# A change to a kernel

A Trainium2 kernel in raw Bass. Each change is traced through the code before it is run; then its result is given, and at the end why.

## The inputs

From the reference program:

~~~python
D_MODEL = 1024
BATCH = 1
SEQ = 2048
DEPTH = 1
CHUNK = 64
Q_BLOCK = 128
N_MEM = 256
EPS = 1e-6
ROPE_THETA = 500000.0
SB_HEADS = 8
SB_HEAD_DIM = D_MODEL // 16
SB_WIDTH = SB_HEADS * SB_HEAD_DIM
DF_HEADS = 4
DF_QK_DIM = D_MODEL // 32
DF_V_DIM = 2 * DF_QK_DIM
DF_WIDTH = DF_HEADS * DF_V_DIM
DF_ROT_DIMS = DF_QK_DIM // 4
MEM_HEADS = 4
MEM_HEAD_DIM = D_MODEL // 16
MEM_WIDTH = MEM_HEADS * MEM_HEAD_DIM
MIX_WIDTH = SB_WIDTH + DF_WIDTH + MEM_WIDTH
PROJ_SIZES = (SB_WIDTH, SB_WIDTH, SB_WIDTH, SB_WIDTH,
              2 * DF_HEADS * DF_QK_DIM, 2 * DF_HEADS * DF_QK_DIM,
              DF_WIDTH, DF_WIDTH,
              MEM_WIDTH, MEM_WIDTH)
PROJ_WIDTH = sum(PROJ_SIZES)
kernel_name = 'hymba_stickbreak_diffattn_memxattn_block'
_drawn_inputs = setup_inputs
def setup_inputs(seed: int = 0) -> dict:
    key = jax.random.key(seed)
    ks = jax.random.split(key, 12)
    f32 = jnp.float32
    x = jax.random.normal(ks[0], (BATCH, SEQ, D_MODEL), f32)
    mem = jax.random.normal(ks[1], (BATCH, N_MEM, D_MODEL), f32)
    offset = jax.random.randint(ks[2], (BATCH, 1), 0, 4096, dtype=jnp.int32)
    positions = (offset + jnp.arange(SEQ, dtype=jnp.int32)[None, :]).astype(jnp.int32)
    w_in = jax.random.normal(ks[3], (DEPTH, D_MODEL, PROJ_WIDTH), f32) * D_MODEL ** -0.5
    w_mem_kv = jax.random.normal(ks[4], (DEPTH, D_MODEL, 2 * MEM_WIDTH), f32) * D_MODEL ** -0.5
    w_out = jax.random.normal(ks[5], (DEPTH, MIX_WIDTH, D_MODEL), f32) * MIX_WIDTH ** -0.5
    g_pre = 1.0 + 0.02 * jax.random.normal(ks[6], (DEPTH, D_MODEL), f32)
    g_post = 1.0 + 0.02 * jax.random.normal(ks[7], (DEPTH, D_MODEL), f32)
    g_mem = 1.0 + 0.02 * jax.random.normal(ks[8], (DEPTH, D_MODEL), f32)
    g_subln = 1.0 + 0.02 * jax.random.normal(ks[9], (DEPTH, DF_V_DIM), f32)
    df_lambda = 0.1 * jax.random.normal(ks[10], (DEPTH, 4, DF_QK_DIM), f32)
    return {'x': x, 'mem': mem, 'positions': positions, 'w_in': w_in, 'w_mem_kv': w_mem_kv,
            'w_out': w_out, 'g_pre': g_pre, 'g_post': g_post, 'g_mem': g_mem,
            'g_subln': g_subln, 'df_lambda': df_lambda}
def setup_inputs(seed=0):
    import zlib
    import numpy as np
    out = dict(_drawn_inputs(seed))
    spreads = {}
    factors = {'g_post': 4.056, 'g_mem': 8.0, 'g_subln': 5.688, 'df_lambda': 4.744}
    for name, (base, spread) in spreads.items():
        noise = np.random.default_rng([zlib.crc32(name.encode()), seed]).standard_normal(out[name].shape)
        drawn = base * np.exp(spread * noise) if base else spread * noise
        out[name] = __import__('jax').numpy.asarray(drawn.astype(out[name].dtype))
    for name, factor in factors.items():
        out[name] = (out[name] * factor).astype(out[name].dtype)
    return out
~~~

## The kernel

This version passes the check below. Parts that the changes do not touch are left out, as marked.

~~~python
from contextlib import ExitStack
import math
import numpy as np
import concourse.bass as bass
from concourse import mybir
F32 = mybir.dt.float32
F32R = mybir.dt.float32r
BF16 = mybir.dt.bfloat16
I32 = mybir.dt.int32
ACT = mybir.ActivationFunctionType
ALU = mybir.AluOpType
AXX = mybir.AxisListType.X
P = 128
D = 1024
S = 2048
DC = D // P
SB = S // P
TQ = 512
NT = S // TQ
# ... lines 20 to 25 left out
WIDE, NARROW = 256, 128
# ... lines 27 to 35 left out
SB_STEPS = [(t, kb, max(0, kb - 4 * t)) for t in range(NT) for kb in range(4 * t + 4)]
N_ST = len(SB_STEPS)
SB_LAST = {t: max(i for i, s in enumerate(SB_STEPS) if s[0] == t) for t in range(NT)}
Z_BANK = (0, 1, 2, 3, 6)
SB_LEAD = 5
SB_PROJECT = ((0, 2, 5), (0, 3, 14), (1, 0, 28), (1, 1, 36))
SB_SPLIT = 20
SB_MULS = [i for i, s in enumerate(SB_STEPS) if s[1] > 0]
DF_STEPS = [(t, kb, max(0, kb - 4 * t), m) for t in range(NT) for kb in range(4 * t + 4) for m in range(2)]
N_DF = len(DF_STEPS)
DF_UNITS = []
for _t in range(NT):
    DF_UNITS += [("max", _t, j, m, c, min(TQ, (4 * _t + j + 1) * P - c * TQ))
                 for j in range(4) for m in range(2) for c in range(_t + 1)]
    DF_UNITS += [("row", _t, 0, m, 0, 0) for m in range(2)]
N_UN = len(DF_UNITS)
def df_unit_range(t):
    idx = [u for u, x in enumerate(DF_UNITS) if x[1] == t]
# ... lines 54 to 63 stand in the diff
def df_order(final):
# ... lines 65 to 71 stand in the diff
        n = 8 * (t + 1)
        units = list(range(*df_unit_range(t + 1))) if t + 1 < NT else []
        body, rows = units[:-2], units[-2:]
        room = max(n - 4, 1)
        for k in range(n):
            out.append(("s", step))
            take = -(-len(body) // max(room - k, 1)) if body else 0
            out += [("u", body.pop(0)) for _ in range(min(take, len(body)))]
            if k == n - 2:
                out += [("u", r) for r in rows]
            if step:
                out.append(("p", step - 1))
            out += DF_AT.get(step, []) + (DF_NEXT.get(step, []) if not final else [])
            if t:
                out += [(e, t - 1) for e, at in (("f", 1), ("l", 3), ("g", 5)) if k == at]
            if final and t == NT - 1 and k >= 8 and k % 3 == 2:
# ... lines 88 to 94 stand in the diff
    ctx = ExitStack()
    with ctx:
        def sb(name, shape, dt, stack=ctx):
            return stack.enter_context(nc.sbuf_tensor(name, shape, dt))
        def sem(name):
            return ctx.enter_context(nc.semaphore(name))
        def dram(name, shape):
            return nc.dram_tensor(name, shape, F32, kind="Internal").ap()
        v_scr = dram("v_scr", (SB_H + DF_H, S, HD))
        gate_scr = dram("gate_scr", (S, D))
        y_scr = dram("y_scr", (S, D))
        rot_scr = dram("rot_scr", (2, P, S))
        ident = sb("ident", [P, P], F32)
        negtri = sb("negtri", [P, P], F32R)
        rotperm = sb("rotperm", [P, P], F32)
        ident_b = sb("ident_b", [P, P], BF16)
        sb_mask = sb("sb_mask", [P, P], BF16)
        df_mask_kq = sb("df_mask_kq", [P, P], BF16)
# ... lines 113 to 121 left out
        ring = sb("ring", [P, 6, TQ], F32)
        v1 = sb("v1", [P, SB, HD + 1], F32)
        acc = sb("acc", [P, 2, 4, HD], F32)
        ps = ctx.enter_context(nc.psum_tensor("ps", [P, 8, 512], F32))
        with ExitStack() as first:
# ... lines 127 to 153 left out
            with ExitStack() as a:
                df_s = [sb(f"df_s{m}", [P, S], F32R, a) for m in range(2)]
                df_m = [sb(f"df_m{m}", [P, S], F32R, a) for m in range(2)]
# ... lines 157 to 167 left out
        mem_x, mem_h, mem_g = (ring[:, 2 * i:2 * i + 2, :].rearrange("p a b -> p (a b)") for i in range(3))
# ... lines 169 to 177 left out
        hi_tmp, lo_tmp = spare[:, 0], spare[:, 1]
        cos_c = w_raw[:, DC * NARROW:DC * NARROW + TQ]
        sin_c = w_raw[:, DC * NARROW + TQ:DC * NARROW + 2 * TQ]
        def col(k, u, n=1):
            return small[:, 8 + 8 * k + 4 * u:8 + 8 * k + 4 * u + n]
        const_in, const_ok = sem("const_in"), sem("const_ok")
        x_in = [sem("x_in0"), sem("x_in1")]
        x_sq, x_var, x_ln, x_y0, x_nr, h_rows = (sem(n) for n in ("x_sq", "x_var", "x_ln", "x_y0", "x_nr", "h_rows"))
        ht_ps, ht_hi_ok, ht_lo_ok = sem("ht_ps"), sem("ht_hi_ok"), sem("ht_lo_ok")
        w_raw_in, w_hi_ok, w_lo_ok, w_free = sem("w_raw_in"), sem("w_hi_ok"), sem("w_lo_ok"), sem("w_free")
        vg_ps, vg_ok, vg_e, vg_ch = sem("vg_ps"), sem("vg_ok"), sem("vg_e"), sem("vg_ch")
        vg_out = [sem("vg_out0"), sem("vg_out1")]
        pos_in, trig_ch, trig_val, trig_out = sem("pos_in"), sem("trig_ch"), sem("trig_val"), sem("trig_out")
        sp_ps, sp_act, sp_dve = sem("sp_ps"), sem("sp_act"), sem("sp_dve")
        sb_z, sb_e, sb_ln, sb_sp, sb_hi, sb_lo, sb_cum, sb_w, sb_o, sb_acc, sb_ch = (
            sem("sb_" + n) for n in ("z", "e", "ln", "sp", "hi", "lo", "cum", "w", "o", "acc", "ch"))
        sb_zero = sem("sb_zero")
        sb_v, sb_yout = [sem("sb_v0"), sem("sb_v1")], [sem("sb_yout0"), sem("sb_yout1")]
        mm_in, mm_sq, mm_ch, mm_ln, mm_y0, mm_h, mm_ps, mm_hi, mm_lo, mm_kv, mm_ka, mm_kd = (
            sem("mm_" + n) for n in ("in", "sq", "ch", "ln", "y0", "h", "ps", "hi", "lo", "kv", "ka", "kd"))
        m_pj, m_qhi, m_qlo = sem("m_pj"), sem("m_qhi"), sem("m_qlo")
        m_s, m_mx, m_nm, m_p, m_t, m_pt, m_o, m_rc, m_y = (
            sem("m_" + n) for n in ("s", "mx", "nm", "p", "t", "pt", "o", "rc", "y"))
# ... lines 201 to 208 stand in the diff
        df_win = sem("df_win")
        df_v = [sem("df_v0"), sem("df_v1")]
        df_yout = [sem("df_yout0"), sem("df_yout1")]
        pool_go = sem("pool_go")
        lam_ch, lam_e = sem("lam_ch"), sem("lam_e")
        wo_in, wo_hi_ok, wo_lo_ok, gpost_in = [sem("wo_in0"), sem("wo_in1")], sem("wo_hi_ok"), sem("wo_lo_ok"), sem("gpost_in")
        o_in, o_xr, o_out = ([sem(f"o_{n}{u}") for u in range(2)] for n in ("in", "xr", "out"))
        o_yg, o_tps, o_thi, o_tlo, o_ps, o_sq, o_ch, o_var, o_ln, o_y0, o_nr, o_n, o_fin = (
            sem("o_" + n) for n in ("yg", "tps", "thi", "tlo", "ps", "sq", "ch", "var", "ln", "y0", "nr", "n", "fin"))
        block = ctx.enter_context(nc.Block())
        y_rows = y_scr.rearrange("(t j p) n -> t p j n", j=4, p=P)
        v_rows = v_scr.rearrange("h (b p) d -> h p b d", p=P)
        w_raw_n = w_raw[:, 0:DC * NARROW]
        @block.sync
        def _(sp):
            for one in (ht_ps, *vg_out, sb_o, sb_acc, *sb_yout, df_t1, df_t2, df_o, df_mx, df_fin, *df_yout, df_pl_p):
                sp.sem_inc(one, 1)
# ... lines 226 to 243 left out
            with sp.Fori(0, N_V) as c:
                sp.wait_ge(w_lo_ok, c * DC + DC)
                sp.dma_start(w_raw[:], w_wide[c + 1]).then_inc(w_raw_in, 16)
                for b in range(8):
                    sp.wait_ge(vg_ok, c * 8 + (8 + b + 1))
                    for r in range(2):
                        sp.dma_start(v_rows[bass.ds(c * 4, 4), :, 2 * b + r, :].rearrange("h p d -> p h d"),
                                     ring[:, b % 2, r * WIDE:(r + 1) * WIDE].rearrange("p (h d) -> p h d", h=4)
                                     ).then_inc(vg_out[b % 2], 16)
            def store_gates(c):
                for b in range(8):
                    sp.wait_ge(vg_ok, c * 8 + (N_V * 8 + 8 + b + 1))
                    for r in range(2):
                        s = (2 * b + r) * P
                        sp.dma_start(gate_scr[s:s + P, bass.ts(c, WIDE)],
                                     ring[:, b % 2, r * WIDE:(r + 1) * WIDE]).then_inc(vg_out[b % 2], 16)
# ... lines 260 to 306 left out
            def load_cos_sin(h, n):
                sp.wait_ge(df_t1, 1 + h * NT + n)
                sp.wait_ge(df_t2, 1 + h * NT + n)
                for q, dst in enumerate((cos_c, sin_c)):
# ... lines 311 to 363 left out
        def _(pe):
# ... lines 365 to 394 left out
            def project(c, n, bank, done, part=None):
                for dc in range(DC) if part is None else range(2 * part, 2 * part + 2):
# ... lines 397 to 404 left out
                if part in (None, 3):
# ... lines 406 to 423 left out
            def sb_sums(h, i):
                j0 = SB_STEPS[i % N_ST][2]
                pe.wait_ge(sb_lo, h * N_ST + (i + 1))
                for part in (sp_hi, ring_r):
                    mm = pe.matmul(ps[:, Z_BANK[i % 5], j0 * P:TQ], negtri[:], part[:, i % 4, j0 * P:TQ], start=False, stop=True,
                                   skip_group_check=True)
                mm.then_inc(sb_cum, 1)
            def sb_values(h, i):
# ... lines 432 to 438 left out
                for j in range(j0, 4):
                    mm = pe.matmul(ps[:, 4 + i % 2, j * (HD + 1):(j + 1) * (HD + 1)], ring[:, 4 + i % 2, j * P:(j + 1) * P],
# ... lines 441 to 443 left out
            def sb_slot(h, i, more):
                for ahead, n, at in SB_PROJECT:
                    if at <= i < at + 4 and (more or not ahead):
                        if i == at:
# ... lines 448 to 450 left out
                        project(h + (C_SB + ahead), n, 7, sp_ps, i - at)
# ... lines 452 to 499 left out
            for p in range(2):
# ... lines 501 to 508 left out
                for i in range(SB + 2):
# ... lines 510 to 520 left out
                    if 1 <= i <= SB:
# ... lines 522 to 524 left out
                        for ab in range(4):
                            mm = pe.transpose(ps[:, 4 + k % 2, ab * P:(ab + 1) * P], ring[:, k % 2, ab * P:(ab + 1) * P], ident[:])
                        mm.then_inc(m_t, 1)
                    if i >= 2:
                        k = i - 2
                        pe.wait_ge(m_y, max(0, p * SB + k - 1))
                        pe.wait_ge(m_pt, p * SB + k + 1)
                        for a in range(2):
                            for b in range(2):
                                mm = pe.matmul(ps[:, 6 + k % 2, a * HD:(a + 1) * HD], ring[:, 2 + k % 2, (2 * a + b) * P:(2 * a + b + 1) * P],
                                               vm[:, b, (2 * p + a) * HD:(2 * p + a + 1) * HD], start=(b == 0), stop=(b == 1))
                        mm.then_inc(m_o, 1)
            def df_unit(h, u):
                kind, t, j, m, c, w = DF_UNITS[u]
                bank = 2 + u % 2
                pe.wait_ge(df_mx, 1 + h * N_UN + max(0, u - 1))
                if kind == "row":
                    pe.wait_ge(df_nm, h * NT + (t + 1))
                    for j in range(4):
                        mm = pe.matmul(ps[0:97, bank, j * P:(j + 1) * P], nm_win[:, m * 4 + j:m * 4 + j + 97], ident_r[:],
                                       start=True, stop=True)
                    mm.then_inc(df_ups, 1)
                    return
# ... lines 548 to 555 stand in the diff
                if c == t:
                    mm = pe.matmul(ps[:, bank, j * P:(j + 1) * P], ident_b[:], df_mask_qk[:], start=False, stop=True,
                                   skip_group_check=True)
                mm.then_inc(df_ups, 1)
            def df_scores(h, i):
                t, kb, j0, m = DF_STEPS[i]
                if kb == 0 and m == 0:
                    pe.wait_ge(df_mx, 1 + h * N_UN + df_unit_range(t)[1])
                if i >= 2:
                    pe.wait_ge(df_e, h * N_DF + (i - 1))
                diag = kb >= 4 * t
                mm = pe.matmul(ps[:, i % 2, j0 * P:TQ], df_s[m][:, kb * P:(kb + 1) * P],
                               df_m[m][:, t * TQ + j0 * P:(t + 1) * TQ], start=True, stop=True)
                if diag:
                    mm = pe.matmul(ps[:, i % 2, j0 * P:(j0 + 1) * P], ident_b[:], df_mask_kq[:], start=False, stop=True,
                                   skip_group_check=True)
                mm.then_inc(df_z, 1)
            def df_values(h, i):
# ... lines 574 to 578 left out
                if kb == 0 and m == 0:
                    pe.wait_ge(df_fin, 1 + h * NT + max(0, t - 1))
                    if t < 2:
                        pe.wait_ge(df_t2, 1 + h * NT + 2 * (t + 1))
                pe.wait_ge(df_e, h * N_DF + (i + 1))
                for j in range(j0, 4):
                    mm = pe.matmul(ps[:, 4 + 2 * (t % 2) + m, j * (HD + 1):(j + 1) * (HD + 1)], ring[:, i % 3, j * P:(j + 1) * P],
                                   v1[:, kb, :], start=(kb == 0 and j == 0), stop=(kb == 4 * t + j), skip_group_check=True)
                mm.then_inc(df_o, 1)
            def df_exchange(h, n):
                if n in (1, 3, 5):
                    pe.wait_ge(df_t2, 1 + h * NT + n)
                pe.wait_ge(df_x, h * NT + (n + 1))
                pe.matmul(ps[:, EX_BANK[n], :], rotperm[:], ring[:, X_SLOT, :], start=True, stop=True).then_inc(df_px, 1)
            def df_project(h, n, part):
                if part == 0 and n in (2, 4):
                    pe.wait_ge(df_fin, 1 + h * NT + (0 if n == 2 else 3))
                if part == 0 and n in (1, 3, 5):
                    pe.wait_ge(df_x, h * NT + n)
                project(h + (C_DF + n // NT), n % NT, PJ_BANK[n], df_pj, part)
# ... lines 599 to 611 left out
            differential(0, DF_START)
            pe.wait_ge(df_set, 6)
# ... lines 614 to 650 left out
        def _(act):
            act.preload_act_table_set("natural_log_exp_and_others")
            def split_hi(c, cols, dc, free, whole=False):
# ... lines 654 to 661 left out
                nc.scalar.activation(w_hi(cols, dc), raw(cols, dc), ACT.Copy).then_inc(w_hi_ok, 1)
# ... lines 663 to 671 left out
            def norm_hi(t, u):
                act.wait_ge(ht_ps, 1 + t + 1)
                for g in range(2):
                    nc.scalar.activation(ht_hi[:, 4 * g:4 * g + 4, bass.ts(t, P)],
                                         ps[:, 2 * u + g, :].rearrange("p (c s) -> p c s", c=4), ACT.Copy).then_inc(ht_hi_ok, 1)
# ... lines 677 to 696 left out
            act.sem_inc(vg_ok, 8)
# ... lines 698 to 703 left out
            with act.Fori(0, N_V) as c:
                for b in range(8):
# ... lines 706 to 710 left out
                    nc.scalar.activation(ring[:, b % 2, :], ps[:, b, :], ACT.Copy).then_inc(vg_ok, 1)
            def gates(c, cols):
                for b in range(8):
# ... lines 714 to 718 left out
                    nc.scalar.activation(ring[:, 2 + b % 2, :], ps[:, b, :], ACT.Exp, scale=-1.0).then_inc(vg_e, 1)
# ... lines 720 to 722 left out
            def sb_exp_z(h, i):
# ... lines 724 to 727 left out
                nc.scalar.activation(ring[:, i % 4, j0 * P:], ps[:, Z_BANK[i % 5], j0 * P:], ACT.Exp).then_inc(sb_e, 1)
            def sb_log(h, i):
                j0 = SB_STEPS[i % N_ST][2]
                act.wait_ge(sb_e, h * N_ST + (i + 1))
                nc.scalar.activation(ring[:, i % 4, j0 * P:], ring[:, i % 4, j0 * P:], ACT.Ln, bias=1.0).then_inc(sb_ln, 1)
            def sb_exp_w(h, i):
# ... lines 734 to 737 left out
                nc.scalar.activation(ring[:, 4 + i % 2, j0 * P:], ps[:, Z_BANK[i % 5], j0 * P:], ACT.Exp).then_inc(sb_w, 1)
            def sb_stack_hi(h, n, k):
# ... lines 740 to 743 left out
                nc.scalar.activation(dst, src, ACT.Copy, scale=scale).then_inc(sp_act, 1)
            def sb_slot(h, i, more):
# ... lines 746 to 751 left out
                for ahead, n, at in SB_PROJECT:
                    if at + 4 <= i < at + 6 and (more or not ahead):
                        for k in (0, 1) if i == at + 4 else (2,):
# ... lines 755 to 770 left out
            for b in range(2):
# ... lines 772 to 782 left out
                for g in range(2):
                    nc.scalar.activation(mt_hi[:, 4 * g:4 * g + 4, b * P:(b + 1) * P],
                                         ps[:, g, :].rearrange("p (c s) -> p c s", c=4), ACT.Copy).then_inc(mm_hi, 1)
            for k in range(4):
# ... lines 787 to 789 left out
                if k < 2:
                    nc.scalar.activation(km_hi[:, k, :], ps[:, 2 + k, 0:NMEM], ACT.Copy).then_inc(mm_ka, 1)
                else:
                    nc.scalar.activation(vm[:, :, (k - 2) * P:(k - 1) * P], ps[:, 2 * k:2 * k + 2, 0:P], ACT.Copy).then_inc(mm_ka, 1)
            for p in range(2):
                for n in range(NT):
                    act.wait_ge(m_pj, p * NT + n + 1)
                    nc.scalar.activation(qm_hi[:, n * TQ:(n + 1) * TQ], ps[:, 6 + n % 2, :], ACT.Copy, scale=HD ** -0.5).then_inc(m_qhi, 1)
                for i in range(SB + 1):
                    if i < SB:
                        act.wait_ge(m_nm, p * SB + i + 1)
                        act.wait_ge(m_t, max(0, p * SB + i - 1))
                        act.wait_ge(m_y, max(0, p * SB + i - 1))
                        for a in range(2):
                            e = nc.scalar.activation(ring[:, i % 2, a * NMEM:(a + 1) * NMEM], ps[:, 2 * (i % 2) + a, 0:NMEM],
                                                     ACT.Exp, bias=col(1, i % 2, 2)[:, a:a + 1], accum_out=col(2, i % 2, 2)[:, a:a + 1])
                        e.then_inc(m_p, 1)
                    if i >= 1:
                        k = i - 1
                        act.wait_ge(m_t, p * SB + k + 1)
                        act.wait_ge(m_o, max(0, p * SB + k - 1))
# ... lines 811 to 825 stand in the diff
            def df_exp(h, i):
                j0 = DF_STEPS[i][2]
                act.wait_ge(df_o, 1 + h * N_DF + max(0, i - 2))
                act.wait_ge(df_z, h * N_DF + (i + 1))
                nc.scalar.activation(ring[:, i % 3, j0 * P:], ps[:, i % 2, j0 * P:], ACT.Exp, scale=DQ ** -0.5).then_inc(df_e, 1)
            def df_move(h, n):
                if n >= 1:
                    act.wait_ge(df_t1, 1 + h * NT + n)
                    act.wait_ge(df_px, h * NT + n)
                act.wait_ge(df_pj, h * NT + (n + 1))
                nc.scalar.activation(ring[:, X_SLOT, :], ps[:, PJ_BANK[n], :], ACT.Copy).then_inc(df_x, 1)
            def differential(h, order, final=False):
                for what, k in order:
                    if what == "s":
                        df_exp(h, k)
                        if not final and DF_SPLIT <= k < DF_SPLIT + DC:
                            split_hi(h + (C_DF + 1), NARROW, k - DF_SPLIT, (df_pj, h * NT + NT))
# ... lines 843 to 849 stand in the diff
                        act.wait_ge(wo_in[k % 2], 16 * (k // 2 + 1))
                        nc.scalar.activation(wo_hi[:, k, :], w_raw[:, (k % 2) * D:(k % 2 + 1) * D], ACT.Copy).then_inc(wo_hi_ok, 1)
            differential(0, DF_START)
            with act.Fori(0, DF_H - 1) as h:
                differential(h, DF_ORDER[False])
            differential(DF_H - 1, DF_ORDER[True], True)
            def out_hi(t, u, free):
                act.wait_ge(o_tps, t + 1)
                if free is not None:
                    act.wait_ge(o_ps, free)
                for g in range(2):
                    nc.scalar.activation(yt_hi[:, u, 4 * g:4 * g + 4, :],
                                         ps[:, 2 * u + g, :].rearrange("p (c s) -> p c s", c=4), ACT.Copy).then_inc(o_thi, 1)
            def out_square(t, u, free):
                if free is not None:
                    act.wait_ge(o_out[u], free)
                    act.wait_ge(o_fin, t - 1)
                for g in range(2):
# ... lines 868 to 884 left out
        def _(dve):
            def split_lo(c, cols, dc):
                dve.wait_ge(w_hi_ok, c * DC + (dc + 1))
                nc.vector.tensor_tensor(w_lo(cols, dc), raw(cols, dc), w_hi(cols, dc).bitcast(F32), ALU.subtract).then_inc(w_lo_ok, 1)
            def newton(var, y0, tmp, y, chain, n):
                nc.vector.tensor_tensor(tmp, y0, y0, ALU.mult).then_inc(chain, 1)
                dve.wait_ge(chain, n + 1)
                nc.vector.tensor_tensor(tmp, tmp, var, ALU.mult).then_inc(chain, 1)
                dve.wait_ge(chain, n + 2)
                nc.vector.tensor_scalar(tmp, tmp, -0.5, 1.5, ALU.mult, ALU.add).then_inc(chain, 1)
                dve.wait_ge(chain, n + 3)
                nc.vector.tensor_tensor(y, tmp, y0, ALU.mult).then_inc(chain, 1)
# ... lines 897 to 903 left out
            prod = ring[:, 0, 0:2 * DQ].rearrange("p (a d) -> p a d", a=2)
            nc.vector.tensor_tensor(prod, lam4[:, :, 0, :], lam4[:, :, 1, :], ALU.mult).then_inc(sb_ch, 1)
            dve.wait_ge(sb_ch, 1)
            nc.vector.tensor_reduce(small[:, 4:6], prod, AXX, ALU.add).then_inc(lam_ch, 1)
            nc.vector.tensor_scalar(gsub_b, gsub_b, 1.0 - LAMBDA_INIT, None, ALU.mult).then_inc(sb_ch, 1)
            def norm_var(t, u):
                dve.wait_ge(x_sq, t + 1)
                nc.vector.tensor_scalar(col(1, u), col(0, u), 1.0 / D, EPS, ALU.mult, ALU.add).then_inc(x_var, 1)
            def norm_rows(t, u):
                dve.wait_ge(x_y0, t + 1)
                newton(col(1, u), col(3, u), col(4, u), col(5, u), x_nr, t * 4)
                nc.vector.scalar_tensor_tensor(out=hb[:, u, :], in0=xb[:, u, :], scalar=col(5, u), in1=gpre_b[:],
                                               op0=ALU.mult, op1=ALU.mult).then_inc(h_rows, 1)
            def norm_lo(t, u):
                for g in range(2):
                    dve.wait_ge(ht_hi_ok, t * 2 + (g + 1))
                    rows = (slice(None), slice(4 * g, 4 * g + 4), bass.ts(t, P))
                    nc.vector.tensor_tensor(ht_lo[rows], ps[:, 2 * u + g, :].rearrange("p (c s) -> p c s", c=4),
                                            ht_hi[rows].bitcast(F32), ALU.subtract).then_inc(ht_lo_ok, 1)
# ... lines 923 to 925 left out
            nc.vector.tensor_tensor(small[:, 6:7], small[:, 2:3], small[:, 3:4], ALU.subtract).then_inc(sb_ch, 1)
            dve.wait_ge(sb_ch, 3)
            nc.vector.tensor_scalar(lam, small[:, 6:7], LAMBDA_INIT, None, ALU.add).then_inc(sb_ch, 1)
# ... lines 929 to 946 left out
            nc.vector.tensor_scalar(ang[:], red[:].bitcast(I32), invf, None, ALU.mult).then_inc(trig_ch, 1)
            dve.wait_ge(trig_ch, 1)
            nc.vector.tensor_scalar(turns[:], ang[:], 1 / two_pi, magic, ALU.mult, ALU.add).then_inc(trig_ch, 1)
            dve.wait_ge(trig_ch, 2)
            nc.vector.tensor_scalar(turns[:], turns[:], magic, None, ALU.subtract).then_inc(trig_ch, 1)
            dve.wait_ge(trig_ch, 3)
            for k, (part, base) in enumerate(((c1, ang), (c2, red), (c3, red))):
                nc.vector.scalar_tensor_tensor(out=red[:], in0=turns[:], scalar=-part, in1=base[:],
                                               op0=ALU.mult, op1=ALU.add).then_inc(trig_ch, 1)
                dve.wait_ge(trig_ch, 4 + k)
            nc.vector.tensor_scalar(turns[:], red[:], math.pi / 2, -two_pi, ALU.is_gt, ALU.mult).then_inc(trig_ch, 1)
            dve.wait_ge(trig_ch, 7)
            nc.vector.scalar_tensor_tensor(out=ang[:], in0=red[:], scalar=math.pi / 2, in1=turns[:],
                                           op0=ALU.add, op1=ALU.add).then_inc(trig_ch, 1)
# ... lines 961 to 966 left out
            def gates(c, cols):
                for b in range(8):
# ... lines 969 to 971 left out
                    e = ring[:, 2 + b % 2, :]
                    dve.wait_ge(vg_e, c * 8 + (b + 1))
                    nc.vector.tensor_scalar(e, e, 1.0, None, ALU.add).then_inc(vg_ch, 1)
# ... lines 975 to 978 left out
                    nc.vector.tensor_tensor(ring[:, b % 2, :], ps[:, b, :], e, ALU.mult).then_inc(vg_ok, 1)
# ... lines 980 to 982 left out
            def sb_softplus(h, i):
                j0 = SB_STEPS[i % N_ST][2]
                dve.wait_ge(sb_ln, h * N_ST + (i + 1))
                sp_ = ring[:, i % 4, j0 * P:]
# ... lines 987 to 990 left out
            def sb_add(h, i):
# ... lines 992 to 1000 left out
                nc.vector.scalar_tensor_tensor(out=a, in0=o[:, :, HD:HD + 1].broadcast_to((P, 4 - j0, HD)), scalar=-1.0, in1=a,
                                               op0=ALU.add, op1=ALU.mult).then_inc(sb_ch, 1)
                dve.wait_ge(sb_ch, h * len(SB_MULS) + (5 + SB_MULS.index(i)))
                nc.vector.tensor_tensor(a, o[:, :, 0:HD], a, ALU.subtract).then_inc(sb_acc, 1)
            def sb_stack_lo(h, n, k):
                cols = slice(n % NT * TQ, (n % NT + 1) * TQ)
                dve.wait_ge(sp_act, h * 12 + (3 * n + 3))
                if k == 0:
                    nc.vector.scalar_tensor_tensor(out=sb_mb[HD:P, cols], in0=ps[0:HD, 7, :], scalar=HD ** -0.5,
                                                   in1=sb_ma[0:HD, cols].bitcast(F32), op0=ALU.mult, op1=ALU.subtract).then_inc(sp_dve, 1)
                if k == 1:
                    nc.vector.tensor_tensor(sb_s[0:HD, cols], ps[HD:P, 7, :], sb_s[HD:P, cols].bitcast(F32),
                                            ALU.subtract).then_inc(sp_dve, 1)
            def sb_slot(h, i, more):
# ... lines 1015 to 1018 left out
                for ahead, n, at in SB_PROJECT:
                    if at + 5 <= i < at + 7 and (more or not ahead):
                        sb_stack_lo(h, ahead * NT + n, i - at - 5)
# ... lines 1022 to 1035 left out
            for b in range(2):
                dve.wait_ge(mm_sq, b + 1)
                nc.vector.tensor_scalar(col(1, b), col(0, b), 1.0 / D, EPS, ALU.mult, ALU.add).then_inc(mm_ch, 1)
                dve.wait_ge(mm_y0, b + 1)
                newton(col(1, b), col(3, b), col(4, b), col(5, b), mm_ch, 5 * b + 1)
                nc.vector.scalar_tensor_tensor(out=mem_h, in0=mem_x, scalar=col(5, b), in1=mem_g,
                                               op0=ALU.mult, op1=ALU.mult).then_inc(mm_h, 1)
                for g in range(2):
                    dve.wait_ge(mm_hi, 2 * b + g + 1)
                    rows = (slice(None), slice(4 * g, 4 * g + 4), slice(b * P, (b + 1) * P))
                    nc.vector.tensor_tensor(mt_lo[rows], ps[:, g, :].rearrange("p (c s) -> p c s", c=4),
                                            mt_hi[rows].bitcast(F32), ALU.subtract).then_inc(mm_lo, 1)
            for k in range(4):
                for dc in range(DC):
                    split_lo(C_MK + k + 1, NARROW, dc)
                if k < 2:
                    dve.wait_ge(mm_ka, k + 1)
                    nc.vector.tensor_tensor(km_lo[:, k, :], ps[:, 2 + k, 0:NMEM], km_hi[:, k, :].bitcast(F32), ALU.subtract).then_inc(mm_kd, 1)
            for p in range(2):
                for n in range(NT):
                    cols = slice(n * TQ, (n + 1) * TQ)
                    dve.wait_ge(m_qhi, p * NT + n + 1)
                    nc.vector.scalar_tensor_tensor(out=qm_lo[:, cols], in0=ps[:, 6 + n % 2, :], scalar=HD ** -0.5,
                                                   in1=qm_hi[:, cols].bitcast(F32), op0=ALU.mult, op1=ALU.subtract).then_inc(m_qlo, 1)
                for i in range(SB + 2):
                    if i < SB:
                        dve.wait_ge(m_s, p * SB + i + 1)
                        nc.vector.tensor_reduce(col(0, i % 2, 2), ps[:, 2 * (i % 2):2 * (i % 2) + 2, 0:NMEM], AXX, ALU.max).then_inc(m_mx, 1)
                        dve.wait_ge(m_mx, p * SB + i + 1)
                        dve.wait_ge(m_p, max(0, p * SB + i - 1))
                        nc.vector.tensor_scalar(col(1, i % 2, 2), col(0, i % 2, 2), -1.0, None, ALU.mult).then_inc(m_nm, 1)
                    if i >= 2:
                        k = i - 2
                        dve.wait_ge(m_o, p * SB + k + 1)
                        dve.wait_ge(m_yout[k % 2], 16 * (p * SB // 2 + k // 2))
                        nc.vector.reciprocal(col(3, k % 2, 2), col(2, k % 2, 2)).then_inc(m_rc, 1)
                        dve.wait_ge(m_rc, p * SB + k + 1)
                        nc.vector.tensor_tensor(acc[:, k % 2, 0:2, :], ps[:, 6 + k % 2, 0:2 * HD].rearrange("p (a d) -> p a d", a=2),
                                                col(3, k % 2, 2).unsqueeze(2).broadcast_to((P, 2, HD)), ALU.mult).then_inc(m_y, 1)
                    if 5 <= i < 5 + DC:
                        split_lo(C_M + p + 1, NARROW, i - 5)
            pmax = small[:, 128:160].rearrange("p (m j c) -> p m j c", m=2, j=4)
            mx8 = small[:, 160:168]
# ... lines 1079 to 1102 stand in the diff
                kind, t, j, m, c, w = DF_UNITS[u]
                dve.wait_ge(df_ups, h * N_UN + (u + 1))
                if kind == "row":
                    nc.vector.tensor_copy(df_m[m][96:97, t * TQ:(t + 1) * TQ], ps[96:97, 2 + u % 2, :]).then_inc(df_mx, 1)
                    return
                nc.vector.tensor_reduce(pmax[:, m, j, c:c + 1], ps[:, 2 + u % 2, 0:w], AXX, ALU.max).then_inc(df_mx, 1)
                if DF_UNITS[u + 1][0] == "row":
                    dve.wait_ge(df_mx, 1 + h * N_UN + (u + 1))
                    nc.vector.tensor_reduce(mx8, pmax.rearrange("p m j c -> p (m j) c")[:, :, 0:t + 1], AXX, ALU.max).then_inc(df_cb, 1)
                    dve.wait_ge(df_cb, h * NT + (t + 1))
                    nc.vector.tensor_scalar(nm_win[:, 96:104], mx8, -1.0, None, ALU.mult).then_inc(df_nm, 1)
            def df_end(h, t):
                o = [ps[:, 4 + 2 * (t % 2) + m, 0:4 * (HD + 1)].rearrange("p (j d) -> p j d", j=4) for m in range(2)]
                a, ch = acc[:, t % 2], h * 24 + 6 * t
                dve.wait_ge(df_o, 1 + h * N_DF + (max(i for i, s in enumerate(DF_STEPS) if s[0] == t) + 1))
                dve.wait_ge(df_yout[t % 2], 1 + h * 32 + (16 if t >= 2 else 0))
                for m in range(2):
                    nc.vector.reciprocal(rc[:, m, :], o[m][:, :, HD]).then_inc(df_fch, 1)
                dve.wait_ge(df_fch, ch + 2)
                nc.vector.tensor_scalar(rc[:, 1, :], rc[:, 1, :], lam, None, ALU.mult).then_inc(df_fch, 1)
                nc.vector.tensor_tensor(a, o[0][:, :, 0:HD], rc[:, 0, :].unsqueeze(2).broadcast_to((P, 4, HD)), ALU.mult).then_inc(df_fch, 1)
                dve.wait_ge(df_fch, ch + 4)
                nc.vector.tensor_tensor(second, o[1][:, :, 0:HD], rc[:, 1, :].unsqueeze(2).broadcast_to((P, 4, HD)), ALU.mult).then_inc(df_fin, 1)
                dve.wait_ge(df_fin, 1 + h * NT + (t + 1))
                nc.vector.tensor_tensor(a, a, second, ALU.subtract).then_inc(df_fch, 1)
                dve.wait_ge(df_fch, ch + 5)
                nc.vector.tensor_tensor(square, a, a, ALU.mult).then_inc(df_fch, 1)
                dve.wait_ge(df_fch, ch + 6)
                nc.vector.tensor_reduce(col(3, 0, 4), square, AXX, ALU.add).then_inc(df_gch, 1)
                dve.wait_ge(df_gch, h * 24 + (6 * t + 1))
                nc.vector.tensor_scalar(col(4, 0, 4), col(3, 0, 4), 1.0 / HD, EPS, ALU.mult, ALU.add).then_inc(df_var, 1)
            def df_norm(h, t):
                a = acc[:, t % 2]
                dve.wait_ge(df_y0, h * NT + (t + 1))
                newton(col(4, 0, 4), col(6, 0, 4), col(5, 1, 4), col(6, 1, 4), df_gch, h * 24 + (6 * t + 1))
                nc.vector.tensor_tensor(a, a, col(6, 1, 4).unsqueeze(2).broadcast_to((P, 4, HD)), ALU.mult).then_inc(df_gch, 1)
                dve.wait_ge(df_gch, h * 24 + (6 * t + 6))
                nc.vector.tensor_tensor(a, a, gsub_b.unsqueeze(1).broadcast_to((P, 4, HD)), ALU.mult).then_inc(df_yok, 1)
            def df_cosine(h, n):
                dve.wait_ge(df_x, h * NT + (n + 1))
                dve.wait_ge(df_cs, h * 128 + 32 * (n + 1))
                if n >= 2:
                    dve.wait_ge(df_x2, h * NT + n)
                nc.vector.tensor_tensor(ring[:, XC_SLOT, :], ring[:, X_SLOT, :], cos_c, ALU.mult).then_inc(df_t1, 1)
            def differential(h, order, final=False):
                for what, k in order:
                    if what == "u":
                        df_unit(h, k)
                    if what == "s" and not final and DF_SPLIT < k <= DF_SPLIT + DC:
                        split_lo(h + (C_DF + 1), NARROW, k - DF_SPLIT - 1)
# ... lines 1153 to 1159 stand in the diff
                        df_norm(h, k)
                    if what == "w":
                        dve.wait_ge(wo_hi_ok, k + 1)
                        nc.vector.tensor_tensor(wo_lo[:, k, :], w_raw[:, (k % 2) * D:(k % 2 + 1) * D], wo_hi[:, k, :].bitcast(F32),
                                                ALU.subtract).then_inc(wo_lo_ok, 1)
            nc.vector.memset(nm_win[:].bitcast(F32), 0.0).then_inc(df_win, 1)
            dve.wait_ge(df_win, 1)
            dve.wait_ge(df_set, 6)
            differential(0, DF_START)
            with dve.Fori(0, DF_H - 1) as h:
                differential(h, DF_ORDER[False])
            differential(DF_H - 1, DF_ORDER[True], True)
            def out_gate(t, u, value):
                dve.wait_ge(o_in[u], value)
                nc.vector.tensor_tensor(yb[:, u, :], yb[:, u, :], gb[:, u, :], ALU.mult).then_inc(o_yg, 1)
            def out_lo(t, u):
                for g in range(2):
                    dve.wait_ge(o_thi, t * 2 + (g + 1))
                    nc.vector.tensor_tensor(yt_lo[:, u, 4 * g:4 * g + 4, :], ps[:, 2 * u + g, :].rearrange("p (c s) -> p c s", c=4),
                                            yt_hi[:, u, 4 * g:4 * g + 4, :].bitcast(F32), ALU.subtract).then_inc(o_tlo, 1)
            def out_norm(t, u, value):
                dve.wait_ge(o_sq, t * 2 + 2)
                nc.vector.tensor_tensor(col(5, u), col(0, u), col(1, u), ALU.add).then_inc(o_ch, 1)
                dve.wait_ge(o_ch, t + 1)
                nc.vector.tensor_scalar(col(2, u), col(5, u), 1.0 / D, EPS, ALU.mult, ALU.add).then_inc(o_var, 1)
                dve.wait_ge(o_y0, t + 1)
                newton(col(2, u), col(4, u), col(5, u), small[:, 4 + u:5 + u], o_nr, t * 4)
                for g in range(2):
                    cols = slice(g * 512, (g + 1) * 512)
                    nc.vector.scalar_tensor_tensor(out=ob[:, u, cols], in0=ps[:, 4 + 2 * u + g, :], scalar=small[:, 4 + u:5 + u],
                                                   in1=gpost_b[:, cols], op0=ALU.mult, op1=ALU.mult).then_inc(o_n, 1)
                dve.wait_ge(o_n, t * 2 + 2)
                dve.wait_ge(o_xr[u], value)
                nc.vector.tensor_tensor(ob[:, u, :], ob[:, u, :], xr[:, u, :], ALU.add).then_inc(o_fin, 1)
# ... lines 1194 to 1212 left out
        def _(pool):
            with pool.Fori(0, SB_H) as h:
                for i in range(N_ST):
                    j0 = SB_STEPS[i % N_ST][2]
                    pool.wait_ge(sb_hi, h * N_ST + (i + 1))
                    pool.sem_inc(pool_go, 1)
                    nc.gpsimd.tensor_tensor(ring_r[:, i % 4, j0 * P:], ring[:, i % 4, j0 * P:],
                                            sp_hi[:, i % 4, j0 * P:].bitcast(F32), ALU.subtract).then_inc(sb_lo, 1)
            pool.wait_ge(m_y, 2 * SB)
            for m in range(2):
                for dst in (df_s, df_m):
                    nc.gpsimd.memset(dst[m][96:P, :].bitcast(F32), 0.0).then_inc(df_set, 1)
            pool.wait_ge(df_set, 4)
            for m in range(2):
                nc.gpsimd.memset(df_s[m][96:97, :].bitcast(F32), 1.0).then_inc(df_set, 1)
            def differential(h):
                for n in range(NT):
# ... lines 1230 to 1237 stand in the diff
            with pool.Fori(0, DF_H) as h:
                differential(h)
            pool.wait_ge(df_t2, 1 + DF_H * NT)
            pool.wait_ge(w_lo_ok, (C_DF + DF_H) * DC)
            for dc in range(DC):
                if dc >= 2:
                    pool.wait_ge(wo_lo_ok, dc - 1)
                nc.gpsimd.dma_start(w_raw[:, (dc % 2) * D:(dc % 2 + 1) * D], w_out[dc * P:(dc + 1) * P, :]).then_inc(wo_in[dc % 2], 16)
def kernel(x, mem, positions, w_in, w_mem_kv, w_out, g_pre, g_post, g_mem, g_subln, df_lambda):
    import concourse.bacc as bacc
    from concourse.bass_utils import run_bass_kernel_spmd
    def tiled(cols):
        return np.ascontiguousarray(cols.reshape(DC, P, -1).transpose(1, 0, 2).reshape(P, -1))
    w = np.asarray(w_in)[0]
    names = ("sb_q", "sb_k", "sb_v", "sb_g", "df_q", "df_k", "df_v", "df_g", "m_q", "m_g")
    sizes = (512, 512, 512, 512, 256, 256, 256, 256, 256, 256)
    part, at = {}, 0
    for name, n in zip(names, sizes):
        part[name] = w[:, at:at + n]
        at += n
    wide = np.concatenate([part[n] for n in ("sb_v", "df_v", "sb_g", "df_g", "m_g")], axis=1)
    wide = np.stack([tiled(wide[:, c * WIDE:(c + 1) * WIDE]) for c in range(N_V + N_G)])
    kv = np.asarray(w_mem_kv)[0]
    def head(q, k, h):
        return np.concatenate([part[q][:, h * HD:(h + 1) * HD], part[k][:, h * HD:(h + 1) * HD]], axis=1)
    narrow = [head("sb_q", "sb_k", h) for h in range(SB_H)]
    narrow += [kv[:, c * P:(c + 1) * P] for c in range(4)]
    narrow += [part["m_q"][:, c * P:(c + 1) * P] for c in range(2)]
# ... lines 1266 to 1296 left out
~~~

## The check

Each version is built for the chip and then run in the instruction-level simulator with its race detector on. The run must end, and the outputs must be finite and agree with the reference within bounds. A version can fail by a data race, a semaphore race, a deadlock, NaN or inf, wrong values, a read of memory that it has not written, or a refusal by the build. The simulator fills memory that was never written with NaN and refuses most reads of bytes that still belong to an earlier tile.

## Change 1, to the kernel above

~~~diff
--- before.py
+++ after.py
@@ -54,10 +54,11 @@
     return idx[0], idx[-1] + 1
 def df_project_at(n, at):
     return {at: [("P", (n, 0))], at + 1: [("P", (n, 1))], at + 2: [("P", (n, 2))], at + 3: [("P", (n, 3)), ("x", n)],
-            at + 5: [("r", n)], at + 7: [("R", n)]}
-DF_AT = {0: [("r", 2)], 2: [("R", 2), ("P", (3, 0))], 3: [("P", (3, 1))], 4: [("P", (3, 2))], 5: [("P", (3, 3)), ("x", 3)],
-         6: [("r", 3)], 8: [("R", 3)]}
-DF_NEXT = df_project_at(4, 57) | df_project_at(5, 65)
+            at + 5: [("r", n)], **{at + 7 + k: [("R", (n, k))] for k in range(4)}}
+DF_AT = {0: [("r", 2)], 1: [("R", (2, 0))], 2: [("R", (2, 1)), ("P", (3, 0))], 3: [("R", (2, 2)), ("P", (3, 1))],
+         4: [("R", (2, 3)), ("P", (3, 2))], 5: [("P", (3, 3)), ("x", 3)], 6: [("r", 3)],
+         **{8 + k: [("R", (3, k))] for k in range(4)}}
+DF_NEXT = df_project_at(4, 57) | df_project_at(5, 68)
 DF_SPLIT = 26
 PJ_BANK, EX_BANK = (4, 4, 6, 6, 4, 4), (5, 5, 7, 7, 5, 5)
 X_SLOT, XC_SLOT, XR_SLOT = 5, 3, 4
@@ -65,7 +66,7 @@
     units = list(range(*df_unit_range(0)))
     out = []
     for part in range(4):
-        out += [("u", units.pop(0)), ("u", units.pop(0)), ("P", (2, part))]
+        out += [("P", (2, part))] + [("u", units.pop(0)) for _ in range(2) if part]
     out += [("x", 2)] + [("u", u) for u in units]
     step = 0
     for t in range(NT):
@@ -88,7 +89,7 @@
                 out.append(("w", (k - 8) // 3))
             step += 1
     return out + [("p", step - 1), ("f", NT - 1), ("l", NT - 1), ("g", NT - 1)]
-DF_START = [e for n in range(2) for e in [("P", (n, p)) for p in range(4)] + [("x", n), ("r", n), ("R", n)]]
+DF_START = [e for n in range(2) for e in [("P", (n, p)) for p in range(4)] + [("x", n), ("r", n)] + [("R", (n, k)) for k in range(4)]]
 DF_ORDER = {final: df_order(final) for final in (False, True)}
 def build(nc, x, mem, positions, w_wide, w_narrow, w_out, g_pre, g_post, g_mem, g_subln,
           df_lambda, const_sq, const_col, out):
@@ -201,8 +202,8 @@
         m_yout = [sem("m_yout0"), sem("m_yout1")]
         df_cs, df_pj, df_x, df_px, df_t1, df_t2, df_x2, df_hi, df_lo = (
             sem("df_" + n) for n in ("cs", "pj", "x", "px", "t1", "t2", "x2", "hi", "lo"))
-        df_pl_a, df_pl_d, df_pl_p, df_rows0, df_set = (
-            sem("df_" + n) for n in ("pl_a", "pl_d", "pl_p", "rows0", "set"))
+        df_pl_a, df_pl_d, df_pl_p, df_set = (
+            sem("df_" + n) for n in ("pl_a", "pl_d", "pl_p", "set"))
         df_ups, df_mx, df_cb, df_nm = (sem("df_" + n) for n in ("ups", "mx", "cb", "nm"))
         df_z, df_e, df_o, df_fin, df_fch, df_var, df_ln, df_y0, df_gch, df_yok = (
             sem("df_" + n) for n in ("z", "e", "o", "fin", "fch", "var", "ln", "y0", "gch", "yok"))
@@ -548,8 +549,7 @@
                 if (j, m, c) == (0, 0, 0):
                     pe.wait_ge(df_pl_a, h * 16 + 4 * (t + 1))
                     pe.wait_ge(df_pl_d, h * 16 + 4 * (t + 1))
-                    pe.wait_ge(df_pl_p, 1 + h * 16 + 4 * (t + 1))
-                    pe.wait_ge(df_rows0, h * 8 + 2 * (t + 1))
+                    pe.wait_ge(df_pl_p, 1 + h * 24 + 6 * (t + 1))
                 qb = 4 * t + j
                 mm = pe.matmul(ps[:, bank, 0:w], df_m[m][:, qb * P:(qb + 1) * P], df_s[m][:, c * TQ:c * TQ + w],
                                start=True, stop=True)
@@ -811,15 +811,18 @@
                         nc.scalar.activation(ring[:, 2 + k % 2, :], ps[:, 4 + k % 2, :], ACT.Copy).then_inc(m_pt, 1)
                     if 4 <= i < 4 + DC:
                         split_hi(C_M + p + 1, NARROW, i - 4, (m_pj, (p + 1) * NT))
-            def df_place_hi(h, n):
+            def df_place_hi(h, n, part):
                 cols = slice(n % NT * TQ, (n % NT + 1) * TQ)
-                if n >= 2:
-                    act.wait_ge(df_pl_d, h * 16 + 4 * (n - 1))
-                    act.wait_ge(df_lo, h * NT + (n - 1))
-                act.wait_ge(df_x2, h * NT + (n + 1))
-                nc.scalar.activation(hi_tmp[:, n % 2, :], ring[:, XR_SLOT, :], ACT.Copy).then_inc(df_hi, 1)
-                act.wait_ge(df_hi, h * NT + (n + 1))
-                for m in range(2):
+                if part == 0:
+                    if n >= 2:
+                        act.wait_ge(df_pl_d, h * 16 + 4 * (n - 1))
+                        act.wait_ge(df_lo, h * NT + (n - 1))
+                    act.wait_ge(df_x2, h * NT + (n + 1))
+                    nc.scalar.activation(hi_tmp[:, n % 2, :], ring[:, XR_SLOT, :], ACT.Copy).then_inc(df_hi, 1)
+                if part in (1, 2):
+                    m = part - 1
+                    if m == 0:
+                        act.wait_ge(df_hi, h * NT + (n + 1))
                     for r in (0, 2 * DQ):
                         k0 = 2 * DQ + m * DQ
                         nc.scalar.activation(df_s[m][r:r + DQ, cols], hi_tmp[k0:k0 + DQ, n % 2, :].bitcast(F32), ACT.Copy).then_inc(df_pl_a, 1)
@@ -843,7 +846,7 @@
                     if what == "x":
                         df_move(h, k)
                     if what == "R":
-                        df_place_hi(h, k)
+                        df_place_hi(h, *k)
                     if what == "l":
                         rsqrt_of(col(4, 0, 4), col(5, 0, 4), col(6, 0, 4), df_var, h * NT + (k + 1), df_ln, df_y0)
                     if what == "w":
@@ -1079,24 +1082,25 @@
             rc = small[:, 168:176].rearrange("p (m j) -> p m j", m=2)
             second = ring[:, 3, 0:256].rearrange("p (j d) -> p j d", j=4)
             square = ring[:, 3, 256:512].rearrange("p (j d) -> p j d", j=4)
-            def df_rotate(h, n):
+            def df_rotate(h, n, part):
                 cols = slice(n % NT * TQ, (n % NT + 1) * TQ)
                 x2 = ring[:, XR_SLOT, :]
-                dve.wait_ge(df_px, h * NT + (n + 1))
-                if n >= 1:
-                    dve.wait_ge(df_hi, h * NT + n)
-                    dve.wait_ge(df_lo, h * NT + n)
-                nc.vector.tensor_tensor(x2, ps[:, EX_BANK[n], :], sin_c, ALU.mult).then_inc(df_t2, 1)
-                dve.wait_ge(df_t2, 1 + h * NT + (n + 1))
-                dve.wait_ge(df_t1, 1 + h * NT + (n + 1))
-                nc.vector.tensor_tensor(x2, x2, ring[:, XC_SLOT, :], ALU.add).then_inc(df_x2, 1)
-                for m in range(2):
-                    nc.vector.memset(df_m[m][96:97, cols].bitcast(F32), 0.0).then_inc(df_rows0, 1)
-                dve.wait_ge(df_hi, h * NT + (n + 1))
-                if n >= 2:
-                    dve.wait_ge(df_pl_p, 1 + h * 16 + 4 * (n - 1))
-                nc.vector.tensor_tensor(lo_tmp[:, n % 2, :], x2, hi_tmp[:, n % 2, :].bitcast(F32), ALU.subtract).then_inc(df_lo, 1)
-                for m in range(2):
+                if part == 0:
+                    dve.wait_ge(df_px, h * NT + (n + 1))
+                    if n >= 1:
+                        dve.wait_ge(df_hi, h * NT + n)
+                        dve.wait_ge(df_lo, h * NT + n)
+                    nc.vector.tensor_tensor(x2, ps[:, EX_BANK[n], :], sin_c, ALU.mult).then_inc(df_t2, 1)
+                    dve.wait_ge(df_t2, 1 + h * NT + (n + 1))
+                    dve.wait_ge(df_t1, 1 + h * NT + (n + 1))
+                    nc.vector.tensor_tensor(x2, x2, ring[:, XC_SLOT, :], ALU.add).then_inc(df_x2, 1)
+                if part == 1:
+                    dve.wait_ge(df_hi, h * NT + (n + 1))
+                    if n >= 2:
+                        dve.wait_ge(df_pl_p, 1 + h * 24 + 6 * (n - 1))
+                    nc.vector.tensor_tensor(lo_tmp[:, n % 2, :], x2, hi_tmp[:, n % 2, :].bitcast(F32), ALU.subtract).then_inc(df_lo, 1)
+                if part >= 2:
+                    m = part - 2
                     for r in (0, DQ):
                         nc.vector.tensor_copy(df_m[m][r:r + DQ, cols], hi_tmp[m * DQ:(m + 1) * DQ, n % 2, :].bitcast(F32)).then_inc(df_pl_d, 1)
             def df_unit(h, u):
@@ -1153,7 +1157,7 @@
                     if what == "r":
                         df_cosine(h, k)
                     if what == "R":
-                        df_rotate(h, k)
+                        df_rotate(h, *k)
                     if what == "f":
                         df_end(h, k)
                     if what == "g":
@@ -1230,8 +1234,12 @@
                     cols = slice(n * TQ, (n + 1) * TQ)
                     pool.wait_ge(df_lo, h * NT + (n + 1))
                     for m in range(2):
+                        pool.wait_ge(df_pl_p, 1 + h * 24 + (6 * n + m))
+                        pool.sem_inc(pool_go, 1)
+                        nc.gpsimd.memset(df_m[m][96:97, cols].bitcast(F32), 0.0).then_inc(df_pl_p, 1)
+                    for m in range(2):
                         for k, (dst, q0, src) in enumerate(((df_s, DQ, 2 * DQ + m * DQ), (df_m, 2 * DQ, m * DQ))):
-                            pool.wait_ge(df_pl_p, 1 + h * 16 + (4 * n + 2 * m + k))
+                            pool.wait_ge(df_pl_p, 1 + h * 24 + (6 * n + 2 + 2 * m + k))
                             pool.sem_inc(pool_go, 1)
                             nc.gpsimd.tensor_scalar(dst[m][q0:q0 + DQ, cols], lo_tmp[src:src + DQ, n % 2, :].bitcast(F32),
                                                     1.0, 0.0, ALU.mult, ALU.add).then_inc(df_pl_p, 1)
~~~

### Trace

1. The hunks, in order.
- H1: `df_project_at`, `DF_AT` and `DF_NEXT` turn one `("R", n)` event into four `("R", (n, k))`. The n = 5 start moves from 65 to 68.
- H2: the `df_order` prelude puts `("P", (2, part))` first and emits two units only when `part` is non-zero.
- H3: `DF_START` uses the four-part R.
- H4: semaphore `df_rows0` is dropped.
- H5: the PE unit wait becomes `1 + h * 24 + 6 * (t + 1)` on `df_pl_p`; the `df_rows0` wait goes.
- H6/H7: ACT `df_place_hi` takes `part`: 0 = hi copy, 1 and 2 = `df_s` copies for m, 3 = nothing.
- H8/H9: DVE `df_rotate` takes `part`: 0 = rotate, 1 = lo, 2 and 3 = `df_m` copies. The row-96 memsets leave DVE.
- H10: Pool gains two memsets of `df_m[m][96:97, cols]` per n, counted on `df_pl_p`.

2. Schedule dictionaries. Could the `|` in `DF_NEXT` overwrite a key? n = 4 at 57 has keys 57..60, 62, 64..67. n = 5 at 68 has 68..71, 73, 75..78. They are disjoint; with 65 they would have collided. The steps of one order number 8+16+24+32 = 80, so 78 is emitted. `DF_AT` has 0..6 and 8..11, with no duplicates, and its single-n sequences are complete: (2,0..3) at 1..4 and (3,0..3) at 8..11.

3. Prelude. t = 0 has 4·2·1 = 8 max units and 2 row units. Parts 1, 2 and 3 pop 6, then `[("u", u) for u in units]` gives 2 max and 2 rows, total 10. No unit is lost and their order is unchanged.

4. Does an early P(2,0) write bank 6 too soon? In the first loop trip its `df_fin` wait needs only 1, which SP's initial increment meets. Before, unit 0 preceded it and waited on placements. The last older use of bank 6 is DVE's `m_y` multiply. PE has `pe.wait_ge(df_set, 6)` after `DF_START`, and Pool reaches `df_set` only past `pool.wait_ge(m_y, 2 * SB)`. That closes the first trip. For h ≥ 1 the wait is 1 + 4h, which is met by the last head's t = 3 `second` multiply. DVE waited `df_fch` ch + 4 before issuing it, so the bank 6 read into `a` is complete, and the counted instruction reads bank 7. Both banks are free. DVE reaches `("f", 3)` before any unit of the new order, so PE blocking there makes no cycle.

5. Pool counts. Per n there are two memsets and four `tensor_scalar`, six in all, 24 per head. For h = 0, n = 0: memset waits 1, 2; copies wait 3, 4, 5, 6; the final value is 7. For n = 3: memsets wait 19, 20; copies wait 21..24; final 25. Head 1 starts at 25 = 1 + 24. Each wait equals the exact number already issued, so the series is consistent.
- PE for t = 0 waits 7 = n 0 complete; for t = 3 it waits 25. Both cover the memsets.
- DVE's lo for n = 4, h = 0 waits 1 + 18 = 19, n = 2 complete, the last reader of `lo_tmp[:, 0]`. For n = 5 it waits 25, n = 3 complete.

6. Is the Pool memset legal? Its operand is SBUF, starts at partition 96, and is cast to F32, the same form as the printed Pool memset of `df_s[m][96:97, :]`. The initial Pool memset of `df_m[m][96:P]` is finished by `pool.wait_ge(df_set, 4)`. The neighbouring copies write rows 64..95 of `df_m`, or `df_s`, disjoint from row 96, and each waits on its predecessor anyway.

7. Does the memset race with row 96's other users?
- Within a head: PE units wait `df_pl_p`; DVE's row copy waits `df_ups` from a later PE instruction. So memset, unit and row copy are ordered.
- Across heads: n = 4 clears columns 0..511, whose old query reads end at step 7. Pool waits `df_lo`, which needs `df_hi`, `df_x2` and `df_px` from a PE exchange after step 60.
- n = 5 clears t = 1's columns, read through step 23. n = 3 of the next head clears t = 3's, read at prior step 79, and its exchange comes in the next order. The skill states that matmuls complete in program order, so `df_px` covers earlier reads.
- The old DVE row write is ordered through `df_mx`, which PE awaits before scores. This closes.

8. Key columns. `df_s` 0..511 are read as kb 0..3 in t = 3, steps 48..55; ACT rewrites them at 65 and 66. Columns 512..1023 are read through step 63 and rewritten at 76 and 77. The exchange semaphore orders both.

9. ACT and DVE parts. ACT gives `df_pl_a` two per part over parts 1 and 2, four per n. DVE gives `df_pl_d` two per part over 2 and 3, four per n. The 4-per-n waits still match. Part 0 on ACT waits `df_pl_d` 4(n−1), the readers of `hi_tmp[n%2]` from n−2, and `df_lo` n−1. DVE copies read `hi_tmp` after part 1's `df_hi` wait. DVE lo reads `x2` after `df_hi`, and ACT issued that copy only after `df_x2`, so the same-engine read-after-write hazard named on the Vector page is covered.

10. Does anything overwrite ring 3 or 4 while the parts are spread? `XC_SLOT` 3 is shared with `second` and `square`. For n = 3, r is at 6 and the add at 8; f(0) is at step 9. In step 9 `DF_AT` is appended before f, so R(3,1) waits `df_hi` first, which proves the add finished. For n = 4, 5, r to R0 spans 62..64 and 73..75; f(2) is at 49 and f(3) at the end. Slot 4 is rewritten only after `df_hi` and `df_lo` of n. Exponentials use slots 0..2. Cosine n = 1 rewrites slot 3 after R(0,1)'s `df_hi` wait.

11. Deadlock. PE's value step 8, emitted in step 9, waits `df_t2` ≥ 1 + 4h + 4, met by R(3,0) in step 8. R(2,0) in step 1 needs n = 2's exchange; its issuing line on PE is left out, but R stays after r at step 0. DVE part 1 needs ACT part 0, an earlier event. Units of t = 2 start at step 8 and need R(2,3) at 4; units of t = 3 start at step 24 and need R(3,3) at 11. Next-head t = 0 units need R(4,3) at 67. Each dependency points backward in the event list. Pool's dependencies run through `df_lo` only, and DVE awaits Pool work of n−2.

12. Left-out lines could name `df_rows0` or `df_pl_p`; the printed ones show no leftover. PE dispatch (599 to 611) is unprinted and unchanged; no printed line has PE consuming R. SP's cosine loads follow `df_t1` and `df_t2`, whose order over n is unchanged and still precedes the t = 3 store.

13. Weighing: no fault is found. The riskiest accesses are Pool's zeroing of row 96 and the early write of bank 6. The first closes by `pool.wait_ge(df_lo, ...)` with PE's new `1 + h * 24 + 6 * (t + 1)` wait, the second by `df_set` and `df_fin`. The forecast is a pass, with residual doubt from unprinted lines.

Verdict before the run: it passes the check (chance of passing: 89 in 100).

### Result

The version passed the check.

## Why change 1 passed

A near version deadlocked:

~~~text
DeadlockException: Deadlock detected!
simulate(): machine quiescent with 27 timeline(s) still parked — deadlock:
  Core 0: DVE waits for an instruction of its own.
  The program has branches, so an instruction said to be still to come may never run.
  Core 0: DVE is stuck at I-11377 (TensorTensor, kernel.py:1093): df_lo (Sem180) is 4 and must be >= 5. DVE I-10879 (TensorTensor, kernel.py:1101) adds 1 on each pass of its loop, and DVE is stuck in that loop at I-11377; 4 more instructions would add to it.
  Core 0: ACT is s
~~~

From that version to this one:

~~~diff
--- before.py
+++ after.py
@@ -59,5 +59,5 @@
          4: [("R", (2, 3)), ("P", (3, 2))], 5: [("P", (3, 3)), ("x", 3)], 6: [("r", 3)],
          **{8 + k: [("R", (3, k))] for k in range(4)}}
-DF_NEXT = df_project_at(4, 57) | df_project_at(5, 65)
+DF_NEXT = df_project_at(4, 57) | df_project_at(5, 68)
 DF_SPLIT = 26
 PJ_BANK, EX_BANK = (4, 4, 6, 6, 4, 4), (5, 5, 7, 7, 5, 5)
~~~

The easiest place to break is the event table. `df_project_at` now spreads four R parts over `at + 7` to `at + 10`, and `df_project_at(4, 57) | df_project_at(5, 68)` merges two dictionaries. With `|` the right operand's list replaces the left one's at an equal key; this is Python's rule for dictionaries, not a fact of the chip.

With 57 and 68 the keys are 57..60, 62, 64..67 and 68..71, 73, 75..78, which share none. With 65 the second set is 65..68, 70, 72..75. Keys 65, 66 and 67 collide, and R(4,1), R(4,2) and R(4,3) vanish while R(4,0) at 64 stays.

R(4,1) is DVE's only `df_lo` increment for n = 4. Four increments from n = 0..3 leave `df_lo` at 4. R(5,0) then runs `dve.wait_ge(df_lo, h * NT + n)`, which is 5 for h = 0. The message prints exactly that: DVE stuck at a TensorTensor with `df_lo` "is 4 and must be >= 5", waiting "for an instruction of its own".

The moved row-96 memsets also hold: PE's `1 + h * 24 + 6 * (t + 1)` counts two memsets and four copies for each n.

The trace in hindsight. The forecast was right. Step 2 decided it: it listed both key sets and saw that a start at 65 would collide, which the near run confirms as a deadlock. Step 5's recount of six `df_pl_p` increments per n, 25 at the end of head 0, also holds.

One statement is false. Step 11 says "Pool's dependencies run through `df_lo` only"; each Pool memset and copy also waits `df_pl_p`, whose first 1 comes from SP's `sp.sem_inc(one, 1)` and the rest from Pool itself. No cycle follows from that.

Steps 11 and 12 rested on left-out PE and SP lines; step 8's ordering by the exchange also uses PE's unprinted dispatch. The pass settles these doubts for the simulator, not for the chip.

To carry over. When a change lengthens the event list that one dictionary builder emits and two such dictionaries are joined with `|`, write out both key sets: an equal key silently drops the earlier events, and a later wait counts on them.
